# A change to a kernel

A Trainium2 kernel in Tile. Each change is traced through the code before it is run; then its result is given, and at the end why.

## The inputs

From the reference program:

~~~python
D_MODEL = 1024
BATCH = 1
SEQ = 2048
DEPTH = 1
DEC_BATCH = 8
DEC_SEQ = 4
PAST_LEN = 8192
PAGE_SIZE = 128
HEAD_DIM = 64
N_HEADS = 8
ATTN_WIDTH = N_HEADS * HEAD_DIM
POOL_WIDTH = D_MODEL // 2
POOL_WINDOWS = (2, 4, 8, 16)
N_POOL_GROUPS = len(POOL_WINDOWS)
POOL_GROUP = POOL_WIDTH // N_POOL_GROUPS
POOL_HIST = max(POOL_WINDOWS) - 1
D_MIX = ATTN_WIDTH + POOL_WIDTH
PROJ_WIDTH = 3 * ATTN_WIDTH + POOL_WIDTH
DIL_PATTERNS = ((128, 1), (512, 4), (2048, 16))
N_STRIDED = 128
MAX_WINDOW = 2048
Q_BLOCK = 128
D_FF = 2816
CONV_WIDTH = 3
EPS = 1e-6
NEG = -1e30
kernel_name = 'hybrid_dilated_attn_pool_convffn_step'
_drawn_inputs = setup_inputs
def setup_inputs(seed: int = 0) -> dict:
    key = jax.random.key(seed)
    ks = jax.random.split(key, 20)
    f32 = jnp.float32
    wb = min(MAX_WINDOW, PAST_LEN)
    def nrm(k, shape, scale):
        return jax.random.normal(k, shape, f32) * scale
    return {
        'x_prompt': nrm(ks[0], (BATCH, SEQ, D_MODEL), 1.0),
        'x_sample': nrm(ks[1], (DEC_BATCH, DEC_SEQ, D_MODEL), 1.0),
        'cache_k': nrm(ks[2], (DEPTH, DEC_BATCH, wb, N_HEADS, HEAD_DIM), 1.0),
        'cache_v': nrm(ks[3], (DEPTH, DEC_BATCH, wb, N_HEADS, HEAD_DIM), 1.0),
        'state_pool': nrm(ks[4], (DEPTH, DEC_BATCH, POOL_HIST, POOL_WIDTH), 1.0),
        'state_ffn_conv': nrm(ks[5], (DEPTH, DEC_BATCH, CONV_WIDTH - 1, 2 * D_FF), 1.0),
        'g_attn_norm': 1.0 + nrm(ks[6], (DEPTH, D_MODEL), 0.02),
        'w_in': nrm(ks[7], (DEPTH, D_MODEL, PROJ_WIDTH), D_MODEL ** -0.5),
        'g_q': 1.0 + nrm(ks[8], (DEPTH, N_HEADS, HEAD_DIM), 0.02),
        'g_k': 1.0 + nrm(ks[9], (DEPTH, N_HEADS, HEAD_DIM), 0.02),
        'w_pool': nrm(ks[10], (DEPTH, N_POOL_GROUPS, POOL_GROUP, POOL_GROUP), POOL_GROUP ** -0.5),
        'pool_scale': 1.0 + nrm(ks[11], (DEPTH, POOL_WIDTH), 0.02),
        'w_out': nrm(ks[12], (DEPTH, D_MIX, D_MODEL), D_MIX ** -0.5),
        'g_ffn_norm': 1.0 + nrm(ks[13], (DEPTH, D_MODEL), 0.02),
        'w_up': nrm(ks[14], (DEPTH, D_MODEL, 2 * D_FF), D_MODEL ** -0.5),
        'conv_w': nrm(ks[15], (DEPTH, CONV_WIDTH, 2 * D_FF), CONV_WIDTH ** -0.5),
        'conv_b': nrm(ks[16], (DEPTH, 2 * D_FF), 0.02),
        'w_down': nrm(ks[17], (DEPTH, D_FF, D_MODEL), D_FF ** -0.5),
    }
def setup_inputs(seed=0):
    import zlib
    import numpy as np
    out = dict(_drawn_inputs(seed))
    spreads = {}
    factors = {'g_attn_norm': 2.707,
     'g_q': 21.479,
     'g_k': 8.074,
     'pool_scale': 4.819,
     'g_ffn_norm': 7.553,
     'conv_b': 14.396}
    for name, (base, spread) in spreads.items():
        noise = np.random.default_rng([zlib.crc32(name.encode()), seed]).standard_normal(out[name].shape)
        drawn = base * np.exp(spread * noise) if base else spread * noise
        out[name] = __import__('jax').numpy.asarray(drawn.astype(out[name].dtype))
    for name, factor in factors.items():
        out[name] = (out[name] * factor).astype(out[name].dtype)
    return out
~~~

## The kernel

This version passes the check below. Parts that the changes do not touch are left out, as marked.

~~~python
import numpy as np
from contextlib import ExitStack
import concourse.bass as bass
import concourse.tile as tile
from concourse import mybir
from concourse._compat import with_exitstack
from concourse.masks import make_identity
F32 = mybir.dt.float32
F32R = mybir.dt.float32r
AF = mybir.ActivationFunctionType
ALU = mybir.AluOpType
AX = mybir.AxisListType
PSUM = bass.MemoryType.PSUM
DRAM = bass.MemoryType.DRAM
P = 128
S = 2048
DM = 1024
KT = DM // P
H = 8
DH = 64
AW = H * DH
DILS = (1, 4, 16)
SB, SN = 8, 4
NSMP = SB * SN
FF = 2816
NF = FF // P
EPS = 1e-6
BIG = 1e32
CH = 512
NCHUNK = S // CH
OW = 2 * DH + 4
PB = 2 * P
GROUPS = (4, 4, 4, 4, 3, 3)
def f32(ap):
    return ap.bitcast(F32)
@with_exitstack
def kernel_body(ctx, tc, ins, cst, outs):
    nc = tc.nc
    (x_prompt, x_sample, cache_k, cache_v, state_pool, state_ffn_conv, g_attn_norm, w_in, g_q, g_k, w_pool,
     pool_scale, w_out, g_ffn_norm, w_up, conv_w, conv_b, w_down) = ins
    c_base, c_sdist, c_snew, c_wnew, c_icnt = cst
    (y_prompt, y_sample, new_k, new_v, new_pool, new_ffn, new_k_s, new_v_s, new_pool_s, new_ffn_s) = outs
# ... lines 43 to 45 left out
    w_in0, w_out0, w_up0, w_down0 = w_in[0], w_out[0], w_up[0], w_down[0]
# ... lines 47 to 51 left out
    cv = cache_v[0].rearrange("b s h d -> b s (h d)")
    const = ctx.enter_context(tc.tile_pool(name="const", bufs=1))
    dram = ctx.enter_context(tc.tile_pool(name="dram", bufs=1, space=DRAM))
    ident = const.tile([P, P], F32, name="ident")
# ... lines 56 to 64 left out
    pl_hi = dram.tile([AW, S], F32, name="pl_hi")
    pl_lo = dram.tile([AW, S], F32, name="pl_lo")
# ... lines 67 to 69 left out
    o_s = [dram.tile([S, 4, OW], F32, name=f"o_s{p}") for p in range(3)]
    h_s = dram.tile([S, DM], F32, name="h_s")
# ... lines 72 to 79 left out
    def norm_rows(pool, xt, g_bc, bufs, tag="xn"):
        xn = pool.tile([P, DM], F32, tag=tag, name="xn", bufs=bufs)
        ss = pool.tile([P, 1], F32, tag="ss", name="ss", bufs=2)
        nc.scalar.activation(xn, xt, AF.Square, accum_out=ss)
        r = rms_scale(pool, ss, 1, DM)
        if g_bc is None:
            nc.scalar.activation(xn, xt, AF.Copy, scale=r)
        else:
            nc.vector.scalar_tensor_tensor(out=xn, in0=xt, scalar=r, in1=g_bc, op0=ALU.mult, op1=ALU.mult)
        return xn
    def split(hi, lo, src):
        nc.scalar.copy(hi, src)
        nc.vector.tensor_tensor(out=lo, in0=src, in1=f32(hi), op=ALU.subtract)
    def transpose_split(psp, tag, bufs, src, hi, lo, col0=0, cols=P):
        for h in range(2):
            tp = psp.tile([P, 4, P], F32, tag=tag, name="tp", bufs=bufs)
            for k in range(4):
                kk = 4 * h + k
                nc.tensor.transpose(tp[:, k, :], src[:, kk * P:(kk + 1) * P], ident)
            split(hi[:, 4 * h:4 * h + 4, :], lo[:, 4 * h:4 * h + 4, :], tp[:, :, col0:col0 + cols])
    TERMS = ((0, 0), (0, 1), (1, 0))
    class Later:
        def __init__(self):
            self.n, self.due = 0, []
        def after(self, k, fn):
            self.due.append((self.n + k, fn))
        def burst(self):
            self.n += 1
            while True:
                now = [x for x in self.due if x[0] <= self.n]
                if not now:
                    break
                self.due = [x for x in self.due if x[0] > self.n]
                for _, fn in now:
                    fn()
        def flush(self):
# ... lines 116 to 121 stand in the diff
        gcol = p1.tile([P, KT], F32, name="gcol")
        pscale = p1.tile([P, 4], F32, name="pscale")
        icnt = p1.tile([P, 16], F32, name="icnt")
        def load_x(t):
            xt = p1.tile([P, DM], F32, tag="x", name="x", bufs=2)
# ... lines 127 to 132 left out
        def rows_to_cols(dst, src, n):
            row = p1.tile([KT, P], F32, tag="t", name="row", bufs=4)
            nc.sync.dma_start(row[:n], src)
            tp = ps1.tile([P, 4, P], F32, tag="tp", name="tpr", bufs=4)
            nc.tensor.transpose(tp[:, 0, :n], row[:n], ident[:n, :n])
# ... lines 138 to 144 stand in the diff
                raw = p1.tile([P, 2, AW], F32, tag="x", name="raw", bufs=2)
                nc.sync.dma_start(raw, wv[:, k0:k0 + 2, j * AW:(j + 1) * AW])
                for k in (k0, k0 + 1):
                    g = gcol[:, k:k + 1]
                    nc.scalar.activation(W[j][:, 0, k, :], raw[:, k - k0, :], AF.Copy, scale=g)
# ... lines 150 to 163 left out
        tp = ps1.tile([P, 4, P], F32, tag="tp", name="tps", bufs=4)
# ... lines 165 to 173 left out
        later = Later()
        def prep(t):
            xt = first[t] if t in first else load_x(t)
            return norm_rows(p1, xt, None, 1)
        def prep_t(xn):
            xh = p1.tile([P, 2, KT, P], F32R, tag="xh", name="xh", bufs=2)
            transpose_split(ps1, "tp", 4, xn, xh[:, 0], xh[:, 1])
            return xh
        def project(t, j, xh):
            ps = ps1.tile([P, AW], F32, tag="mm", name="ps", bufs=4)
            n = 0
            for k in range(KT):
                for a, b in TERMS:
                    nc.tensor.matmul(ps, xh[:, a, k, :], W[j][:, b, k, :], start=n == 0, stop=n == 3 * KT - 1)
                    n += 1
            (finish_qk if j < 2 else finish_v if j == 2 else finish_u)(t, j, ps)
            later.burst()
        def tp4(src, tag="tp"):
            tp = ps1.tile([P, 4, P], F32, tag=tag, name="tp", bufs=4)
# ... lines 193 to 243 left out
        def mix_group(g, d, n, hi, lo, lag, done=None):
# ... lines 245 to 248 left out
            ps = ps1.tile([P, AW], F32, tag="mm", name="pp", bufs=4)
# ... lines 250 to 268 left out
                    d = p1.tile([P, SB, SN], F32, tag="cv", name="ds", bufs=4)
# ... lines 270 to 293 left out
        def pool_group(t, g, ue):
            c0 = (t - 1) * P
            if True:
                cur = window_sums(ue[:, g], g, lambda x, a, b: x[:, a:b], "cv", [P, 15 + PB], 15 + PB)
                d = p1.tile([P, PB], F32, tag="cv", name="d", bufs=4)
# ... lines 299 to 304 left out
                m = p1.tile([P, 2, PB], F32R, tag="mx", name="mx", bufs=2)
# ... lines 306 to 309 left out
        def store_pool(src, n, dst):
            tp = ps1.tile([P, 4, P], F32, tag="tp", name="tpn", bufs=4)
# ... lines 312 to 315 left out
            nc.sync.dma_start(dst, o[:n])
        xh0 = {t: prep_t(prep(t)) for t in (-1, 0)}
        xn = prep(1)
        for j in range(4):
# ... lines 320 to 348 stand in the diff
            for j in range(4):
                s = conv_b if j == 3 else conv_w[0, j:j + 1]
                row = p2.tile([2 * NF, P], F32, tag="row", name="row", bufs=2)
# ... lines 352 to 354 left out
                nc.vector.tensor_copy(cw[:, j, :], tp[:, 0, :2 * NF])
            stv = state_ffn_conv[0].rearrange("b r c -> (b r) c")
            for j in range(11):
                sf = p2.tile([2 * SB, 4 * P], F32, tag="row", name="sf", bufs=2)
                nc.sync.dma_start(sf, stv[:, j * 4 * P:(j + 1) * 4 * P])
# ... lines 360 to 373 stand in the diff
                if p == 0:
                    nc.sync.dma_start(d, vs.rearrange("(n i) f -> i n f", i=P))
                elif p == 1:
                    for J in range(4):
                        nc.sync.dma_start(d[:, 4 * J:4 * J + 4, :],
                                          vs[J * CH:(J + 1) * CH].rearrange("(i c) f -> i c f", c=4))
                else:
# ... lines 381 to 402 stand in the diff
                hr = slice(half * DH, (half + 1) * DH)
                nc.sync.dma_start(f32(KH[hr]), kT_hi[rows, :])
                nc.sync.dma_start(f32(KL[hr]), kT_lo[rows, :])
            tab = p2.tile([P, 3, 2 * P], F32, tag="tab", name="tab", bufs=2)
            nc.gpsimd.tensor_scalar(out=tab, in0=base, scalar1=2.0 ** -(h + 1), scalar2=None, op0=ALU.mult)
# ... lines 408 to 411 left out
        def views(h, p, idx):
# ... lines 413 to 415 left out
            lo = blk - 1 if blk else 0
# ... lines 417 to 419 left out
        def scores(it):
            h, p, pr = it
# ... lines 422 to 425 left out
            Sp = ps2.tile([P, 2, 2 * P], F32, tag="S", name="Sp", bufs=3)
            Pt = p2.tile([P, 2, 2 * P], F32, tag="P", name="Pt", bufs=4)
# ... lines 428 to 453 left out
        def values(it, res, PT):
            h, p, pr = it
            hp, h2 = divmod(h, 2)
            st, Pt, blocks = res
            if h2 == 0 and pr == 0:
                pair_o[p] = p2.tile([P, 16, OW], F32, tag="O", name="O", bufs=4)
            O = pair_o[p]
# ... lines 461 to 464 left out
            for j, (s, i4, n, b, m) in enumerate(blocks):
                nc.tensor.matmul(Op[:, i4, :], PT[:, j, :], pair_v[hp][p][:, b, v0:v0 + DH + 1],
                                 start=n == 0, stop=n == m - 1)
            o0 = h2 * (DH + 2)
            if pr % 2:
# ... lines 470 to 477 stand in the diff
        for i in range(len(items) + 3):
            if i < len(items):
                h, p, pr = items[i]
                if p == 0 and pr == 3 and h + 1 < H:
# ... lines 482 to 589 stand in the diff
        sdist = p4.tile([NSMP, 3, P], F32, name="sdist")
        nc.sync.dma_start(sdist, c_sdist)
        snew = p4.tile([NSMP, H, SN], F32, name="snew")
        nc.sync.dma_start(snew, c_snew)
        wnew = p4.tile([NSMP, SN], F32, name="wnew")
# ... lines 595 to 616 stand in the diff
            return t
        near = [None]
        def sample_scores(b, n):
            q = sq("qb")
# ... lines 621 to 627 left out
        def sample_new():
            q = sq("qs", NSMP)
            nc.sync.dma_start(q, q_smp)
            for d in range(SN):
                kn = sq("kn", NSMP)
                nc.sync.dma_start(kn, k_smp[:, 3 - d:7 - d, :])
                nc.vector.tensor_tensor(out=kn, in0=kn, in1=q, op=ALU.mult)
                nc.vector.tensor_reduce(out=Tn[:, :, d], in_=heads(kn), axis=AX.X, op=ALU.add)
            nc.vector.tensor_tensor(out=Tn, in0=Tn, in1=snew, op=ALU.add)
        def sample_softmax(h):
# ... lines 638 to 644 stand in the diff
            nc.vector.tensor_reduce(out=m[:, 0:1], in_=Tr.rearrange("p a i -> p (a i)"), axis=AX.X, op=ALU.min)
            nc.vector.tensor_reduce(out=m[:, 1:2], in_=Tn[:, h, :], axis=AX.X, op=ALU.min)
            nc.vector.tensor_tensor(out=m[:, 0:1], in0=m[:, 0:1], in1=m[:, 1:2], op=ALU.min)
            nc.scalar.activation(Tr, Tr, AF.Exp, bias=m[:, 0:1], scale=-1.0, accum_out=m[:, 2:3])
# ... lines 649 to 654 left out
                tq = ps4.tile([P, 3, NSMP], F32, tag="dn", name="tq", bufs=4)
# ... lines 656 to 659 left out
        def sample_values(b, n):
            tot = None
            for p in range(3):
                V = cache_rows(cv, b, n, p, near)
                prod = sq("pv")
                nc.vector.tensor_tensor(out=heads(prod), in0=heads(V),
                                        in1=ST[:, p, :, b, n, None].to_broadcast([P, H, DH]), op=ALU.mult)
                if tot is None:
# ... lines 668 to 675 stand in the diff
                lhs = sel[:, P - 1 - (SN * b + n):2 * P - 1 - (SN * b + n)]
                nc.tensor.matmul(acc, lhs, hi, start=True, stop=False)
                nc.tensor.matmul(acc, lhs, lo, start=False, stop=True)
# ... lines 679 to 692 left out
        fill = [(sample_scores, b, n) for b in range(SB) for n in range(SN)]
# ... lines 694 to 696 left out
        def fill_step():
            while second:
                second.pop(0)()
            if fill:
                f = fill.pop(0)
                g = f[0](*f[1:])
# ... lines 703 to 721 stand in the diff
                ps = ps4.tile([P, CH], F32, tag="up", name="pu", bufs=4)
                i = 0
                for k in range(KT):
                    for a, b in TERMS:
                        nc.tensor.matmul(ps[:, :n], w[:, a, k, :], hs[b][:, k, c0:c0 + n],
                                         start=i == 0, stop=i == 3 * KT - 1)
# ... lines 728 to 738 stand in the diff
            for k in range(4):
                nc.tensor.transpose(tp[:, k, :NSMP], attn_s[:, k * P:(k + 1) * P], ident[:NSMP, :NSMP])
# ... lines 741 to 762 stand in the diff
            spans = [(0, T // 2), (T // 2, T // 2)] if last else [(0, CH)]
            nt = 5 if last else 4
            win = [tau * P for tau in range(4)] + [TM - P]
            def spread(pss, prompt, sample):
                if not last:
                    return [(prompt, pss[0])]
# ... lines 769 to 809 stand in the diff
                return o
# ... lines 811 to 817 stand in the diff
            def down(i0, n, act):
                fin = i0 + n == NF
                for half in range(2):
                    wd = []
                    for k in range(0, n, 2):
                        wd += load_rows(w_down0[:(i0 + n) * P], i0 + k, half)
                    for tau in range(nt):
                        c0 = win[tau]
                        r0 = P - NSMP if tau == 4 else 0
                        ps = ps4.tile([P, CH], F32, tag="dn", name="pd", bufs=4)
# ... lines 828 to 831 left out
                        ysl = ya[tau][r0:P, half * CH:(half + 1) * CH]
                        nc.vector.tensor_tensor(out=ysl, in0=ysl, in1=ps[r0:P], op=ALU.add)
                        if fin and half == 1:
                            if tau == 4:
                                nc.sync.dma_start(ys, ya[tau][r0:P])
                            else:
                                nc.sync.dma_start(y_prompt[0, c * CH + tau * P:c * CH + (tau + 1) * P, :], ya[tau])
            i0 = 0
            pend = None
            for n in GROUPS:
# ... lines 842 to 865 stand in the diff
    diff = qi + P - ki
    ok = (diff >= 0) & (diff <= P)
# ... lines 868 to 883 left out
def kernel(**inputs):
# ... lines 885 to 888 left out
    for name in _INS:
        a = np.ascontiguousarray(inputs[name])
        arrays[f"in_{name}_dram"] = a
        ins.append(nc.dram_tensor(f"in_{name}_dram", a.shape, mybir.dt.from_np(a.dtype), kind="ExternalInput").ap())
    for i, a in enumerate(_constants()):
        arrays[f"const_{i}_dram"] = a
        cst.append(nc.dram_tensor(f"const_{i}_dram", a.shape, F32, kind="ExternalInput").ap())
    for i, shape in enumerate(_OUTS):
        outs.append(nc.dram_tensor(f"out_{i}_dram", shape, F32, kind="ExternalOutput").ap())
# ... lines 898 to 901 left out
~~~

## The check

Each version is built for the chip and then run in the instruction-level simulator with its race detector on. The run must end, and the outputs must be finite and agree with the reference within bounds. A version can fail by a data race, a semaphore race, a deadlock, NaN or inf, wrong values, a read of memory that it has not written, or a refusal by the build. The simulator fills memory that was never written with NaN and refuses most reads of bytes that still belong to an earlier tile. Tile gives a tile its slot at its first write; tiles of one tag take their slots in the order in which the code first writes them, while other ready work may be reordered; a deadlock over slots is found when the kernel is built. The race detector takes semaphore waits and drains, with what follows from them, as order. Queue order serves between TensorE's matmuls and transposes, except in the row-tile case below; on another engine it does not order a compute instruction's write after an earlier compute instruction's read, whatever the distance. It also counts as data races, when nothing orders them, two engines on one PSUM bank and 32-partition quadrant, reads included; two matmuls from different row tiles of one tiling mode into one bank and quadrant; and two Pool instructions in which different Q7 cores both read or both write the same 16 partitions, the cores being counted from each operand's start partition. A wait on an engine's compute instruction covers its earlier compute instructions. Most reads of SBUF or PSUM bytes last written under another tensor's name are refused, padding included.

## Change 1, to the kernel above

~~~diff
--- before.py
+++ after.py
@@ -116,6 +116,8 @@
             while self.due:
                 self.burst()
     with tc.tile_pool(name="p1", bufs=1) as p1, tc.tile_pool(name="ps1", bufs=1, space=PSUM) as ps1:
+        W = [p1.tile([P, 2, KT, AW], F32R, name=f"W{j}") for j in (2, 0, 1, 3)]
+        W = [W[1], W[2], W[0], W[3]]
         g_b = [p1.tile([P, AW], F32, name=f"g_b{j}") for j in range(2)]
         w_pl = p1.tile([P, 2, 4, P], F32R, name="w_pl")
         spT = p1.tile([P, 4, SB * 15], F32, name="spT")
@@ -138,7 +140,6 @@
             nc.vector.tensor_copy(dst, tp[:, 0, :n])
         rows_to_cols(gcol, g_attn_norm.rearrange("l (k p) -> (l k) p", p=P), KT)
         first = {-1: load_x(-1)}
-        W = [p1.tile([P, 2, KT, AW], F32R, name=f"W{j}") for j in range(4)]
         wv = w_in0.rearrange("(k p) f -> p k f", p=P)
         for j in range(4):
             for k0 in range(0, KT, 2):
@@ -320,29 +321,31 @@
             for t in (-1, 0):
                 project(t, j, xh0[t])
         xh = prep_t(xn)
-        for t in range(1, S // P):
-            if t + 1 < S // P:
-                xn = prep(t + 1)
+        NT = S // P
+        for t in range(1, NT - 2):
+            xn = prep(t + 1)
             for j in range(4):
                 project(t, j, xh)
-                if j == 1 and t + 1 < S // P:
+                if j == 1:
                     nxt = prep_t(xn)
             xh = nxt
+        xn = prep(NT - 1)
+        ends = {NT - 2: xh}
+        for t, j in ((0, 0), (0, 1), (1, 0), (1, 1), (0, 3), (1, 3), (0, 2), (1, 2)):
+            if (t, j) == (1, 0):
+                ends[NT - 1] = prep_t(xn)
+            project(NT - 2 + t, j, ends[NT - 2 + t])
         later.flush()
     const2 = ctx.enter_context(tc.tile_pool(name="const2", bufs=1))
     cw = const2.tile([P, 4, 2 * NF], F32, name="cw")
-    stT = const2.tile([P, 2 * NF, 2 * SB], F32, name="stT")
-    carry_f = const2.tile([P, 2 * NF, 18], F32, name="carry_f")
-    pw_ctx = ExitStack()
-    pw = pw_ctx.enter_context(tc.tile_pool(name="pw", bufs=1))
-    wo = [pw.tile([P, 2, KT, CH], F32R, name="wo0"), None]
-    def load_wo(pool, half, raw_pool, raw_tag, raw_bufs):
-        wov = w_out0.rearrange("(k p) f -> p k f", p=P)
-        for k in range(0, KT, 2):
-            raw = raw_pool.tile([P, 2, CH], F32, tag=raw_tag, name="rawo", bufs=raw_bufs)
-            nc.sync.dma_start(raw, wov[:, k:k + 2, half * CH:(half + 1) * CH])
-            split(wo[half][:, 0, k:k + 2], wo[half][:, 1, k:k + 2], raw)
+    stT = const2.tile([P, 2 * NF, 2 * SB + 2], F32, name="stT")
+    TM = CH + NSMP
+    ph = ctx.enter_context(tc.tile_pool(name="ph", bufs=1))
+    def h_tiles():
+        return [ph.tile([P, KT, TM], F32R, tag=f"h{i}", name=f"h{i}", bufs=1) for i in range(2)]
+    wov = w_out0.rearrange("(k p) f -> p k f", p=P)
     with tc.tile_pool(name="p2", bufs=1) as p2, tc.tile_pool(name="ps2", bufs=1, space=PSUM) as ps2:
+        qk_first = p2.tile([P, 3, S], F32R, tag="QK", name="QK", bufs=2)
         base = p2.tile([P, 3, 2 * P], F32, name="base")
         nc.sync.dma_start(base, c_base.rearrange("r p k -> p r k"))
         def parameters():
@@ -360,14 +363,15 @@
                 tp = ps2.tile([P, 4, 2 * SB], F32, tag="PT", name="tps3", bufs=3)
                 for c in range(4):
                     nc.tensor.transpose(tp[:, c, :], sf[:, c * P:(c + 1) * P], ident[:2 * SB, :2 * SB])
-                nc.vector.tensor_copy(stT[:, 4 * j:4 * j + 4, :], tp)
+                nc.vector.tensor_copy(stT[:, 4 * j:4 * j + 4, 0:2 * SB], tp)
+            nc.vector.memset(stT[:, :, 2 * SB:], 0.0)
         evac = [0]
         V = None
         def load_v(hp):
             V = []
             vs = v_s[:, hp * P:(hp + 1) * P]
             for p in range(3):
-                t = p2.tile([P, 16, P + 2], F32, tag="V", name=f"V{p}", bufs=5)
+                t = p2.tile([P, 16, P + 2], F32, tag="V", name=f"V{p}", bufs=4)
                 nc.gpsimd.memset(t[:, :, 0:1], 1.0)
                 nc.gpsimd.memset(t[:, :, P + 1:P + 2], 1.0)
                 d = t[:, :, 1:P + 1]
@@ -381,22 +385,22 @@
                     nc.sync.dma_start(d, vs.rearrange("(i c) f -> i c f", c=16))
                 V.append(t)
             return V
-        def store_o(p, hp, O):
+        def store_o(p, hp, O, half):
             dst = o_s[p][:, hp, :]
+            s = slice(8 * half, 8 * half + 8)
             if p == 0:
-                nc.sync.dma_start(dst.rearrange("(n i) f -> i n f", i=P), O)
+                nc.sync.dma_start(dst.rearrange("(n i) f -> i n f", i=P)[:, s], O[:, s])
             elif p == 1:
-                for J in range(4):
+                for J in (2 * half, 2 * half + 1):
                     nc.sync.dma_start(dst[J * CH:(J + 1) * CH].rearrange("(i c) f -> i c f", c=4),
                                       O[:, 4 * J:4 * J + 4, :])
             else:
-                nc.sync.dma_start(dst.rearrange("(i c) f -> i c f", c=16), O)
+                nc.sync.dma_start(dst.rearrange("(i c) f -> i c f", c=16)[:, s], O[:, s])
         def load_head(h):
             hp, h2 = divmod(h, 2)
             rows = slice(h * DH, (h + 1) * DH)
-            Q = p2.tile([P, S], F32R, tag="Q", name="Q", bufs=2)
-            KH = p2.tile([P, S], F32R, tag="KH", name="KH", bufs=2)
-            KL = p2.tile([P, S], F32R, tag="KL", name="KL", bufs=2)
+            qk = qk_first if h == 0 else p2.tile([P, 3, S], F32R, tag="QK", name="QK", bufs=2)
+            Q, KH, KL = (qk[:, i, :] for i in range(3))
             nc.sync.dma_start(f32(Q[0:DH]), qT_hi[rows, :])
             nc.sync.dma_start(f32(Q[DH:P]), qT_lo[rows, :])
             for half in range(2):
@@ -470,8 +474,9 @@
                 nc.scalar.copy(O[:, 2 * pr - 2:2 * pr + 2, o0:o0 + DH + 1], Op)
             if pr % 4 == 3:
                 nc.gpsimd.tensor_copy(O[:, 2 * pr - 6:2 * pr + 2, o0 + DH + 1], st)
-            if h2 == 1 and pr == 7:
-                store_o(p, hp, O)
+            if h2 == 1 and pr % 4 == 3:
+                store_o(p, hp, O, pr // 4)
+        wo0 = h_tiles()
         load_head(0)
         items = [(h, p, pr) for h in range(H) for p in range(3) for pr in range(8)]
         res, PTs = {}, {}
@@ -482,108 +487,134 @@
                     load_head(h + 1)
                 if (h, p, pr) == (1, 1, 0):
                     parameters()
-                if (h, p, pr) == (5, 1, 0):
-                    load_wo(pw, 0, p2, "T4", 2)
+                if (h, p) == (6, 1) and pr % 2 == 0:
+                    raw = p2.tile([P, 2, CH], F32, tag="raw", name="rawo", bufs=1)
+                    nc.sync.dma_start(raw, wov[:, pr:pr + 2, 0:CH])
+                    split(wo0[0][:, pr:pr + 2, 0:CH], wo0[1][:, pr:pr + 2, 0:CH], raw)
                 res[i] = scores(items[i])
             if 0 <= i - 2 < len(items):
                 PTs[i - 2] = turn(items[i - 2], res[i - 2])
             if 0 <= i - 3 < len(items):
                 values(items[i - 3], res.pop(i - 3), PTs.pop(i - 3))
-    with tc.tile_pool(name="p3", bufs=1) as p3, tc.tile_pool(name="ps3", bufs=1, space=PSUM) as ps3:
-        wo[1] = p3.tile([P, 2, KT, CH], F32R, name="wo1")
-        g_ffn_b = p3.tile([P, DM], F32, name="g_ffn_b")
+    with tc.tile_pool(name="p4", bufs=1) as p4, tc.tile_pool(name="ps4", bufs=1, space=PSUM) as ps4:
+        later = Later()
+        def raw_tile():
+            return p4.tile([P, KT, P], F32, tag="raw", name="raw", bufs=3)
+        def w_tile():
+            return p4.tile([P, 2, KT, P], F32R, tag="w", name="w", bufs=6)
+        def sq(name, rows=P, dt=F32):
+            return p4.tile([rows, AW], dt, tag="sq", name=name, bufs=8)
+        def load_rows(view, k0, half):
+            raw = raw_tile().rearrange("p (a k) f -> p a (k f)", a=2)
+            n = min(2, view.shape[0] // P - k0)
+            nc.sync.dma_start(raw[:, :n], view[k0 * P:(k0 + n) * P, half * CH:(half + 1) * CH]
+                              .rearrange("(k p) f -> p k f", p=P))
+            w = w_tile().rearrange("p a (b k) f -> p a b (k f)", b=2)
+            split(w[:, 0, :n], w[:, 1, :n], raw[:, :n])
+            return [w[:, :, i, :] for i in range(n)]
+        def load_pool(c):
+            mB = p4.tile([P, 2, 4, TM], F32R, tag="act", name="mB", bufs=2)
+            for i, src in enumerate((pl_hi, pl_lo)):
+                nc.sync.dma_start(f32(mB[:, i, :, 0:CH]), src.rearrange("(g p) t -> p g t", p=P)
+                                  [:, :, c * CH:(c + 1) * CH])
+            return mB
+        mBs = {0: load_pool(0)}
+        g_ffn_b = p4.tile([P, DM], F32, name="g_ffn_b")
         nc.sync.dma_start(g_ffn_b, g_ffn_norm.to_broadcast([P, DM]))
-        load_wo(p3, 1, p3, "raw", 3)
-        def merge(r0):
-            Om = p3.tile([P, 3, 4, OW], F32, tag="om", name="om", bufs=2)
+        wo = [[[wo0[b][:, k, 0:CH] for b in range(2)] for k in range(KT)], []]
+        for k in range(0, KT, 2):
+            wo[1] += [[w[:, b, :] for b in range(2)] for w in load_rows(w_out0, k, 1)]
+        def merge(t):
+            r0 = t * P
+            Om = []
             for p in range(3):
-                nc.sync.dma_start(Om[:, p], o_s[p][r0:r0 + P])
-            M, E, F, R = (p3.tile([P, 3, 4, 2], F32, tag=t, name=t, bufs=2) for t in ("M", "E", "F", "R"))
-            mT = Om[:, :, :, DH + 1::DH + 2]
-            lT = Om[:, :, :, 0:2 * DH + 3:2 * DH + 2]
-            nc.vector.tensor_tensor(out=M[:, 0], in0=mT[:, 0], in1=mT[:, 1], op=ALU.min)
-            nc.vector.tensor_tensor(out=M[:, 0], in0=M[:, 0], in1=mT[:, 2], op=ALU.min)
+                o = p4.tile([P, 4, OW], F32, tag="ex", name="om", bufs=5)
+                nc.sync.dma_start(o, o_s[p][r0:r0 + P])
+                Om.append(o)
+            M, E, F, R = (p4.tile([P, 3, 4, 2], F32, tag=t, name=t, bufs=2) for t in ("M", "E", "F", "R"))
+            mT = [o[:, :, DH + 1::DH + 2] for o in Om]
+            lT = [o[:, :, 0:2 * DH + 3:2 * DH + 2] for o in Om]
+            nc.vector.tensor_tensor(out=M[:, 0], in0=mT[0], in1=mT[1], op=ALU.min)
+            nc.vector.tensor_tensor(out=M[:, 0], in0=M[:, 0], in1=mT[2], op=ALU.min)
             for p in range(3):
-                nc.vector.tensor_tensor(out=E[:, p], in0=mT[:, p], in1=M[:, 0], op=ALU.subtract)
+                nc.vector.tensor_tensor(out=E[:, p], in0=mT[p], in1=M[:, 0], op=ALU.subtract)
             nc.scalar.activation(E, E, AF.Exp, scale=-1.0)
-            nc.vector.tensor_tensor(out=F, in0=E, in1=lT, op=ALU.mult)
+            for p in range(3):
+                nc.vector.tensor_tensor(out=F[:, p], in0=E[:, p], in1=lT[p], op=ALU.mult)
             nc.vector.tensor_tensor(out=M[:, 0], in0=F[:, 0], in1=F[:, 1], op=ALU.add)
             nc.vector.tensor_tensor(out=M[:, 0], in0=M[:, 0], in1=F[:, 2], op=ALU.add)
             nc.vector.reciprocal(R[:, 0], M[:, 0])
             for p in range(3):
                 nc.vector.tensor_tensor(out=E[:, p], in0=E[:, p], in1=R[:, 0], op=ALU.mult)
-            at = p3.tile([P, AW], F32, tag="at", name="at", bufs=2)
-            t2 = p3.tile([P, AW], F32, tag="t2", name="t2", bufs=2)
+            at = p4.tile([P, AW], F32, tag="cv", name="at", bufs=4)
+            t2 = p4.tile([P, AW], F32, tag="cv", name="t2", bufs=4)
             for p in range(3):
                 d = at if p == 0 else t2
                 for h2 in range(2):
                     nc.vector.tensor_tensor(
                         out=d.rearrange("p (a b d) -> p a b d", b=2, d=DH)[:, :, h2, :],
-                        in0=Om[:, p, :, 1 + h2 * (DH + 1):1 + h2 * (DH + 1) + DH],
+                        in0=Om[p][:, :, 1 + h2 * (DH + 1):1 + h2 * (DH + 1) + DH],
                         in1=E[:, p, :, h2, None].to_broadcast([P, 4, DH]), op=ALU.mult)
                 if p:
                     nc.vector.tensor_tensor(out=at, in0=at, in1=t2, op=ALU.add)
             return at
         def merge_t(at):
-            tp = ps3.tile([P, 4, P], F32, tag="tp", name="tpa", bufs=4)
+            tp = ps4.tile([P, 4, P], F32, tag="dn", name="tpa", bufs=4)
             for k in range(4):
                 nc.tensor.transpose(tp[:, k, :], at[:, k * P:(k + 1) * P], ident)
-            mA = p3.tile([P, 2, 4, P], F32R, tag="mA", name="mA", bufs=2)
-            split(mA[:, 0], mA[:, 1], tp)
-            return mA
-        def load_pool(c):
-            mB = p3.tile([P, 2, 4, CH], F32R, tag="mB", name="mB", bufs=2)
-            for i, src in enumerate((pl_hi, pl_lo)):
-                nc.sync.dma_start(f32(mB[:, i]), src.rearrange("(g p) t -> p g t", p=P)[:, :, c * CH:(c + 1) * CH])
-            return mB
+            hi, lo = (sq(n, dt=F32R).rearrange("p (k t) -> p k t", k=4) for n in ("mh", "ml"))
+            split(hi, lo, tp)
+            return hi, lo
         def load_res(t):
-            y = p3.tile([P, DM], F32, tag="y", name="y", bufs=3)
+            y = p4.tile([P, DM], F32, tag="ya", name="ya", bufs=5)
             nc.sync.dma_start(y, xp[t * P:(t + 1) * P, :])
             return y
-        def out_half(t, half, mA, mB, y):
-            ps = ps3.tile([P, CH], F32, tag="mm", name="po", bufs=4)
-            i = 0
+        def out_part(ps, part, t, half):
             c0 = t % 4 * P
-            for k in list(range(4, KT)) + list(range(4)):
-                for a, b in TERMS:
-                    lhs = mA[:, a, k, :] if k < 4 else mB[:, a, k - 4, c0:c0 + P]
-                    nc.tensor.matmul(ps, lhs, wo[half][:, b, k, :], start=i == 0, stop=i == 3 * KT - 1)
-                    i += 1
-            ysl = y[:, half * CH:(half + 1) * CH]
-            nc.vector.tensor_tensor(out=ysl, in0=ysl, in1=ps, op=ALU.add)
+            for k in range(4):
+                for i, (a, b) in enumerate(TERMS):
+                    lhs = mBs[t // 4][:, a, k, c0:c0 + P] if part == 0 else mAs[t][a][:, k, :]
+                    nc.tensor.matmul(ps, lhs, wo[half][k + 4 * (1 - part)][b], start=part == 0 and k == 0 and i == 0,
+                                     stop=part == 1 and k == 3 and i == 2)
+            later.burst()
         def turn_norm(t, xn):
-            hn = p3.tile([P, 2, KT, P], F32R, tag="hn", name="hn", bufs=2)
-            transpose_split(ps3, "tp", 4, xn, hn[:, 0], hn[:, 1])
+            hn = w_tile()
+            transpose_split(ps4, "dn", 4, xn, hn[:, 0], hn[:, 1])
             for i, dst in enumerate((hn_hi, hn_lo)):
                 nc.sync.dma_start(dst.rearrange("(k p) t -> p k t", p=P)[:, :, t * P:(t + 1) * P], f32(hn[:, i]))
         NT = S // P
-        mBs = {0: load_pool(0)}
-        ys_ = {0: load_res(0)}
-        mA = merge_t(merge(0))
-        pend = None
-        for t in range(NT):
-            c = t // 4
-            if t % 4 == 1 and c + 1 < NCHUNK:
+        res, mAs, ats = {}, {}, {}
+        groups = [tuple(range(4))] + [(t, t + 1) for t in range(4, NT, 2)]
+        for t in groups[0]:
+            res[t] = load_res(t)
+            ats[t] = merge(t)
+        for gi, grp in enumerate(groups):
+            c = grp[0] // 4
+            if grp[0] % 4 == 0 and c + 1 < NCHUNK:
                 mBs[c + 1] = load_pool(c + 1)
-            y = ys_.pop(t)
-            at = None
-            if t + 1 < NT:
-                ys_[t + 1] = load_res(t + 1)
-                at = merge((t + 1) * P)
-            out_half(t, 0, mA, mBs[c], y)
-            if pend:
-                turn_norm(*pend)
-            nxt = merge_t(at) if at is not None else None
-            out_half(t, 1, mA, mBs[c], y)
-            nc.sync.dma_start(h_s[t * P:(t + 1) * P, :], y)
-            pend = (t, norm_rows(p3, y, g_ffn_b, 2))
-            mA = nxt
-        turn_norm(*pend)
-    pw_ctx.close()
-    with tc.tile_pool(name="p4", bufs=1) as p4, tc.tile_pool(name="ps4", bufs=1, space=PSUM) as ps4:
-        nc.vector.memset(carry_f, 0.0)
+            nxt = groups[gi + 1] if gi + 1 < len(groups) else ()
+            for half in range(2):
+                pss = {}
+                for t in grp:
+                    pss[t] = ps4.tile([P, CH], F32, tag="up", name="po", bufs=4)
+                    out_part(pss[t], 0, t, half)
+                for i, t in enumerate(grp):
+                    if t in ats:
+                        mAs[t] = merge_t(ats.pop(t))
+                    out_part(pss[t], 1, t, half)
+                    ysl = res[t][:, half * CH:(half + 1) * CH]
+                    nc.vector.tensor_tensor(out=ysl, in0=ysl, in1=pss[t], op=ALU.add)
+                    if half == (1 if gi == 0 else 0) and i < len(nxt):
+                        n = nxt[i]
+                        res[n] = load_res(n)
+                        ats[n] = merge(n)
+                        later.after(2, lambda n=n: mAs.update({n: merge_t(ats.pop(n))}) if n in ats else None)
+                    if half == 1:
+                        y = res.pop(t)
+                        nc.sync.dma_start(h_s[t * P:(t + 1) * P, :], y)
+                        xn = norm_rows(p4, y, g_ffn_b, 3, tag="raw")
+                        later.after(3, lambda t=t, xn=xn: turn_norm(t, xn))
         wuv = w_up0.rearrange("(k p) f -> p k f", p=P)
-        TM = CH + NSMP
         ST = p4.tile([P, 3, H, SB, SN], F32, name="ST")
         STf = ST.rearrange("p a h b n -> p a h (b n)")
         attn_s = p4.tile([NSMP, AW], F32, name="attn_s")
@@ -595,22 +626,20 @@
         nc.sync.dma_start(wnew, c_wnew)
         pn = p4.tile([NSMP, H, SN], F32, name="pn")
         rL = p4.tile([NSMP, H], F32, name="rL")
-        sel32 = p4.tile([P, 2 * P], F32, tag="sq", name="sel32", bufs=5)
+        sel32 = sq("sel32")
         sel = p4.tile([P, 2 * P], F32R, name="sel")
         nc.vector.memset(sel32, 0.0)
         nc.vector.memset(sel32[:, P - 1:P], 1.0)
-        nc.vector.tensor_copy(sel, sel32)
+        nc.vector.tensor_copy(sel, sel32[:, 0:2 * P])
         def heads(ap):
             return ap.rearrange("p (h d) -> p h d", d=DH)
-        def sq(name, rows=P, bufs=5):
-            return p4.tile([rows, AW], F32, tag="sq", name=name, bufs=bufs)
         def cache_rows(c, b, n, p, near):
             if p == 0:
                 if n == 0:
                     near[0] = p4.tile([P, AW], F32, tag="near", name="near", bufs=1)
                     nc.sync.dma_start(near[0], c[b, S - P:S, :])
                 return near[0]
-            t = p4.tile([P, AW], F32, tag="far", name="far", bufs=3)
+            t = sq("far")
             src = c[b, S - 4 * P:S, :].rearrange("(i n) f -> n i f", n=4) if p == 1 else \
                 c[b].rearrange("(i n) f -> n i f", n=16)
             nc.sync.dma_start(t, src[n])
@@ -638,7 +667,7 @@
             tp = ps4.tile([P, 4, P], F32, tag="dn", name="tps", bufs=4)
             for p in range(3):
                 nc.tensor.transpose(tp[:NSMP, p, :], STf[:, p, h, :], ident)
-            Tr = p4.tile([NSMP, 3, P], F32, tag="sq", name="Tr", bufs=5)
+            Tr = sq("Tr", NSMP)[:, 0:3 * P].rearrange("p (a i) -> p a i", a=3)
             nc.vector.scalar_tensor_tensor(out=Tr, in0=sdist, scalar=2.0 ** -(h + 1), in1=tp[:NSMP, 0:3, :],
                                            op0=ALU.mult, op1=ALU.add)
             m = p4.tile([NSMP, 4], F32, tag="sm", name="sm", bufs=2)
@@ -668,8 +697,7 @@
                     tot = prod
                 else:
                     nc.vector.tensor_tensor(out=tot, in0=tot, in1=prod, op=ALU.add)
-            hi = p4.tile([P, AW], F32R, tag="sq", name="shi", bufs=5)
-            lo = p4.tile([P, AW], F32R, tag="sq", name="slo", bufs=5)
+            hi, lo = sq("shi", dt=F32R), sq("slo", dt=F32R)
             split(hi, lo, tot)
             def total():
                 acc = ps4.tile([P, AW], F32, tag="dn", name="sacc", bufs=4)
@@ -703,19 +731,11 @@
                 if g:
                     second.append(g)
         def load_cols(c0):
-            raw = p4.tile([P, KT, P], F32, tag="raw", name="raw", bufs=3)
+            raw = raw_tile()
             nc.sync.dma_start(raw, wuv[:, :, c0:c0 + P])
-            w = p4.tile([P, 2, KT, P], F32R, tag="w", name="wu", bufs=6)
+            w = w_tile()
             split(w[:, 0], w[:, 1], raw)
             return w
-        def load_rows(view, k0, half):
-            raw = p4.tile([P, 2, CH], F32, tag="raw", name="raw", bufs=3)
-            n = min(2, view.shape[0] // P - k0)
-            nc.sync.dma_start(raw[:, :n], view[k0 * P:(k0 + n) * P, half * CH:(half + 1) * CH]
-                              .rearrange("(k p) f -> p k f", p=P))
-            w = p4.tile([P, 2, 2, CH], F32R, tag="w", name="wd", bufs=6)
-            split(w[:, 0, :n], w[:, 1, :n], raw[:, :n])
-            return [w[:, :, i, :] for i in range(n)]
         def up_proj(w, hs, spans):
             res = []
             for c0, n in spans:
@@ -728,11 +748,13 @@
                         i += 1
                 res.append(ps)
             return res
-        def sample_rows(hs):
-            y = p4.tile([P, DM], F32, tag="ya", name="ya", bufs=5)
+        hs_s = p4.tile([P, 2, KT, NSMP], F32R, name="hs_s")
+        smp = {}
+        def sample_mix():
+            y = smp["y"] = p4.tile([P, DM], F32, tag="ya", name="ya", bufs=5)
             nc.vector.memset(y[0:P - NSMP], 0.0)
             nc.sync.dma_start(y[P - NSMP:P], xs)
-            mx = p4.tile([P, 2, KT, P], F32R, tag="w", name="mx", bufs=6)
+            mx = smp["mx"] = w_tile()
             nc.vector.memset(f32(mx[:, :, :, 0:P - NSMP]), 0.0)
             c0 = P - NSMP
             tp = ps4.tile([P, 4, P], F32, tag="dn", name="tpa", bufs=4)
@@ -741,22 +763,35 @@
             split(mx[:, 0, 0:4, c0:], mx[:, 1, 0:4, c0:], tp[:, :, :NSMP])
             for a in range(2):
                 nc.vector.tensor_copy(mx[:, a, 4:8, c0:], f32(mix_s[:, a]))
-            for half in range(2):
-                ps = ps4.tile([P, CH], F32, tag="dn", name="po", bufs=4)
-                i = 0
-                for k0 in range(0, KT, 2):
-                    w = load_rows(w_out0, k0, half)
-                    for k in (k0, k0 + 1):
-                        for a, b in TERMS:
-                            nc.tensor.matmul(ps, mx[:, a, k, :], w[k - k0][:, b, :], start=i == 0, stop=i == 3 * KT - 1)
-                            i += 1
-                ysl = y[c0:P, half * CH:(half + 1) * CH]
-                nc.vector.tensor_tensor(out=ysl, in0=ysl, in1=ps[c0:P], op=ALU.add)
-            g_b2 = p4.tile([P, DM], F32, tag="raw", name="g_b2", bufs=3)
-            nc.sync.dma_start(g_b2, g_ffn_norm.to_broadcast([P, DM]))
-            xn = norm_rows(p4, y, g_b2, 3, tag="raw")
-            transpose_split(ps4, "dn", 4, xn, hs[0][:, :, CH:TM], hs[1][:, :, CH:TM], col0=c0, cols=NSMP)
-            return y
+        def sample_proj(half, k0):
+            if k0 == 0:
+                smp["ps"] = ps4.tile([P, CH], F32, tag="dn", name="po", bufs=4)
+            ps, mx, y = smp["ps"], smp["mx"], smp["y"]
+            w = load_rows(w_out0, k0, half)
+            def products():
+                for k in (k0, k0 + 1):
+                    for i, (a, b) in enumerate(TERMS):
+                        nc.tensor.matmul(ps, mx[:, a, k, :], w[k - k0][:, b, :], start=k == 0 and i == 0,
+                                         stop=k == KT - 1 and i == 2)
+                if k0 == KT - 2:
+                    ysl = y[P - NSMP:P, half * CH:(half + 1) * CH]
+                    nc.vector.tensor_tensor(out=ysl, in0=ysl, in1=ps[P - NSMP:P], op=ALU.add)
+            return products
+        def sample_norm():
+            xn = norm_rows(p4, smp["y"], g_ffn_b, 3, tag="raw")
+            return lambda: transpose_split(ps4, "dn", 4, xn, hs_s[:, 0], hs_s[:, 1], col0=P - NSMP, cols=NSMP)
+        fill += [(sample_mix,)] + [(sample_proj, h, k) for h in range(2) for k in range(0, KT, 2)] + [(sample_norm,)]
+        def store_ffn_state():
+            nfo = new_ffn[0, 0]
+            nfs = new_ffn_s[0].rearrange("b r c -> (b r) c")
+            for j in range(11):
+                tp = ps4.tile([P, 4, P], F32, tag="dn", name="tpf", bufs=4)
+                for k in range(4):
+                    nc.tensor.transpose(tp[:18, k, :], stT[:, 4 * j + k, :], ident)
+                o = p4.tile([18, 4 * P], F32, tag="cv", name="nfo", bufs=4)
+                nc.vector.tensor_copy(o, tp[:18])
+                nc.sync.dma_start(nfs[:, j * 4 * P:(j + 1) * 4 * P], o[0:16])
+                nc.sync.dma_start(nfo[:, j * 4 * P:(j + 1) * 4 * P], o[16:18])
         for c in range(NCHUNK):
             last = c == NCHUNK - 1
             T = TM if last else CH
@@ -769,41 +804,47 @@
                 h = T // 2
                 return [(prompt[:, 0:h], pss[0][:, :h]), (prompt[:, h:CH], pss[1][:, :CH - h]),
                         (sample, pss[1][:, CH - h:h].rearrange("p (b n) -> p b n", n=SN))]
-            hs = [p4.tile([P, KT, TM], F32R, tag=f"h{i}", name=f"h{i}", bufs=1) for i in range(2)]
+            first = {ct: load_cols(ct * P) for ct in (0, NF)}
+            hs = h_tiles()
             for i, src in enumerate((hn_hi, hn_lo)):
                 for k in range(0, KT, 4):
                     nc.sync.dma_start(f32(hs[i][:, k:k + 4, 0:CH]), src.rearrange("(k p) t -> p k t", p=P)
                                       [:, k:k + 4, c * CH:(c + 1) * CH])
             ya = []
-            for tau in range(4):
-                y = p4.tile([P, DM], F32, tag="ya", name="ya", bufs=5)
-                nc.sync.dma_start(y, h_s[c * CH + tau * P:c * CH + (tau + 1) * P, :])
-                ya.append(y)
+            def load_h():
+                for tau in range(4):
+                    y = p4.tile([P, DM], F32, tag="ya", name="ya", bufs=5)
+                    nc.sync.dma_start(y, h_s[c * CH + tau * P:c * CH + (tau + 1) * P, :])
+                    ya.append(y)
+                if last:
+                    ya.append(smp["y"])
             if last:
                 while fill or second:
                     fill_step()
-                ya.append(sample_rows(hs))
+                nc.scalar.copy(hs[0][:, :, CH:TM], f32(hs_s[:, 0]))
+                nc.vector.tensor_copy(hs[1][:, :, CH:TM], f32(hs_s[:, 1]))
             def conv_tile(ct):
-                w = load_cols(ct * P)
+                w = first.pop(ct) if ct in first else load_cols(ct * P)
                 pss = up_proj(w, hs, spans)
-                ex = p4.tile([P, 2 + CH], F32, tag="ex", name="ex", bufs=3)
-                nc.vector.tensor_copy(ex[:, 0:2], carry_f[:, ct, 16:18])
+                later.burst()
+                ex = p4.tile([P, 2 + CH], F32, tag="ex", name="ex", bufs=5)
+                nc.vector.tensor_copy(ex[:, 0:2], stT[:, ct, 16:18])
                 es = None
                 if last:
                     es = p4.tile([P, SB, 6], F32, tag="es", name="es", bufs=2)
-                    nc.vector.tensor_copy(es[:, :, 0:2], stT[:, ct, :].rearrange("p (b r) -> p b r", r=2))
+                    nc.vector.tensor_copy(es[:, :, 0:2], stT[:, ct, 0:16].rearrange("p (b r) -> p b r", r=2))
+                o = p4.tile([P, TM], F32, tag="cv", name="cv", bufs=4)
+                osm = o[:, CH:TM].rearrange("p (b n) -> p b n", n=SN)
                 for d, s in spread(pss, ex[:, 2:2 + CH], es[:, :, 2:6] if last else None):
                     nc.scalar.copy(d, s)
-                nc.vector.tensor_copy(carry_f[:, ct, 16:18], ex[:, CH:CH + 2])
-                o = p4.tile([P, TM], F32, tag="cv", name="cv", bufs=5)
+                for d, s in spread(pss, o[:, 0:CH], osm):
+                    nc.scalar.activation(d, s, AF.Identity, bias=cw[:, 3, ct:ct + 1], scale=cw[:, 2, ct:ct + 1])
+                nc.vector.tensor_copy(stT[:, ct, 16:18], ex[:, CH:CH + 2])
                 pieces = [(o[:, 0:CH], [ex[:, j:j + CH] for j in range(3)])]
                 if last:
-                    nc.vector.tensor_copy(carry_f[:, ct, 0:16].rearrange("p (b r) -> p b r", r=2), es[:, :, 4:6])
-                    pieces.append((o[:, CH:TM].rearrange("p (b n) -> p b n", n=SN),
-                                   [es[:, :, j:j + SN] for j in range(3)]))
+                    nc.vector.tensor_copy(stT[:, ct, 0:16].rearrange("p (b r) -> p b r", r=2), es[:, :, 4:6])
+                    pieces.append((osm, [es[:, :, j:j + SN] for j in range(3)]))
                 for d, e in pieces:
-                    nc.vector.tensor_scalar(out=d, in0=e[2], scalar1=cw[:, 2, ct:ct + 1], scalar2=cw[:, 3, ct:ct + 1],
-                                            op0=ALU.mult, op1=ALU.add)
                     for j in (1, 0):
                         nc.vector.scalar_tensor_tensor(out=d, in0=e[j], scalar=cw[:, j, ct:ct + 1], in1=d,
                                                        op0=ALU.mult, op1=ALU.add)
@@ -811,7 +852,7 @@
             def up_pair(i, slot, act):
                 gt = conv_tile(i)
                 vt = conv_tile(NF + i)
-                sg = p4.tile([P, TM], F32, tag="cv", name="sg", bufs=5)
+                sg = p4.tile([P, TM], F32, tag="cv", name="sg", bufs=4)
                 nc.scalar.activation(sg[:, :T], gt[:, :T], AF.Silu)
                 nc.vector.tensor_tensor(out=vt[:, :T], in0=vt[:, :T], in1=sg[:, :T], op=ALU.mult)
                 split(act[:, 0, slot, :T], act[:, 1, slot, :T], vt[:, :T])
@@ -842,24 +883,18 @@
                 act = p4.tile([P, 2, 4, TM], F32R, tag="act", name="act", bufs=2)
                 for s in range(n):
                     up_pair(i0 + s, s, act)
-                    if s == 0 and pend:
+                    if i0 + s == 0:
+                        load_h()
+                    if s == (0 if i0 + n < NF else n - 1) and pend:
                         down(*pend)
                     fill_step()
                     if s == 1:
                         fill_step()
                 pend = (i0, n, act)
                 i0 += n
+            if last:
+                store_ffn_state()
             down(*pend)
-        nfo = new_ffn[0, 0]
-        nfs = new_ffn_s[0].rearrange("b r c -> (b r) c")
-        for j in range(11):
-            tp = ps4.tile([P, 4, P], F32, tag="dn", name="tpf", bufs=4)
-            for k in range(4):
-                nc.tensor.transpose(tp[:18, k, :], carry_f[:, 4 * j + k, :], ident)
-            o = p4.tile([18, 4 * P], F32, tag="cv", name="nfo", bufs=5)
-            nc.vector.tensor_copy(o, tp[:18])
-            nc.sync.dma_start(nfs[:, j * 4 * P:(j + 1) * 4 * P], o[0:16])
-            nc.sync.dma_start(nfo[:, j * 4 * P:(j + 1) * 4 * P], o[16:18])
 def _constants():
     qi = np.arange(P)[:, None]
     ki = np.arange(2 * P)[None, :]
~~~

### Trace

1. The diff in order.
   - The W tiles are created first, with their order permuted.
   - The last two phase-1 tiles are projected in the order q, k, q, k, u, u, v, v.
   - `carry_f` is folded into `stT` (18 columns). `pw` is replaced by `ph`, tags `h0`/`h1`.
   - In p2: one `QK` tile, V with 4 bufs, halved `store_o`, and `wo0` loaded at head 6.
   - p3 is merged into p4, using tags `act`, `ex`, `cv`, `sq`, `w`, `raw`, `ya` and banks `dn`/`up`.
   - Groups of 4 then 2 tiles run with `Later`.
   - The sample projection becomes fill steps, and `hs_s` is added.
   - `first` prefetch and `load_h` are added. The conv start moves to ScalarE. One `down` moves, and the state store runs before the last `down`.

2. W. The names are 2, 0, 1, 3, and `[W[1], W[2], W[0], W[3]]` restores W0, W1, W2, W3. Indices are right.

3. Phase-1 tail. The loop ends at t=13 with `xh` holding tile 14, then `prep(15)` runs. `ends[15]` takes the other `xh` slot once tile 13 is projected. All eight (t, j) pairs occur, and each j sees 14 before 15. The bodies of `finish_*` are left out, so their tag pressure cannot be traced.

4. `stT`. Does anything read columns 16:18 unwritten? `parameters()` copies 0:16 and runs `memset(stT[:, :, 2 * SB:], 0.0)`, so chunk 0 gets zero history. In the last chunk `es` reads 0:16 before `es[:, :, 4:6]` overwrites it. `store_ffn_state` follows all 44 conv tiles, and its transpose gives 18 rows by 128. Written throughout.

5. p2. `QK` holds the same three rows of S in two slots. `load_head(h + 1)` needs the slot of h-1, whose scores are finished by then. Is V with 4 slots circular? A new pair's second and third tiles wait for the present pair's first and second. Those readers depend on no new V. Space per partition: +34816 (h) -32768 (pw) +4096 (raw) -8192 (T4) -8320 (V) +352 -3168, a decrease.

6. `store_o`. At pr=3, `O` columns 0..7 are filled by the copies at pr=1 and 3 and by the gpsimd copy. At pr=7, columns 8..15 are. For p=1 the halves take J=0,1 and J=2,3. All 132 fields are covered by both heads. Sound.

7. `wo0`. pr=0,2,4,6 at (6,1) fill k=0..7, columns 0:CH, and only those are read. The chunk's `hs` reuses `h0`/`h1` after the last output product. Each `hs` column read has been written: 0:CH by DMA, CH:TM by the two copies in the last chunk. `hs_s` itself comes from `sample_norm`, and `while fill or second` finishes it.

8. Output arithmetic. Part 0 uses `wo[half][k + 4]` with pool rows, part 1 uses `wo[half][k]` with attention rows. Start is only at part 0, k=0, i=0; stop is at part 1, k=3, i=2. The four open groups have four `up` tiles, so each has its own bank and no start clears another's bits. That is the zero-region rule of the Trainium skill's PSUM page. `up` 4 and `dn` 4 make 8 banks.

9. `cv`, four slots, in the first four merges. at0, t2, at1, t2, then at2, t2, at3 leave at0..at3 held, and t2 of merge 3 needs a fifth. Is this a deadlock? at0 is released by the transposes in `merge_t(0)`. They need at0 and a `dn` bank, and neither of these depends on merge 3. This other ready work can be scheduled while that write waits, and no later `cv` tile precedes the release. It resolves, though it is the tightest ordering.

10. `sq`, eight slots. Group 0 holds 4×2. Tile 4's transpose is due two bursts after t=0 in half 1, at t=2, when the pair of tile 0 is finished. Tile 5's falls at t=3, after tile 1. Later groups hold 4 tiles, again eight.

11. `raw`, three slots. In half 1 of group 0, xn0, xn1, xn2 are held. The burst of t=3's `out_part` fires xn0's turn before xn3 is written. After tile 15 two are held, and the third slot serves `load_cols` until the conv bursts release them. `turn_norm` of 14 and 15 is traced in chunk 0, before chunk 3 reads `hn_hi`.

12. `w`, six slots. `wo[1]` holds four and hn uses two. Later `mx`, one sample w and two `wd` make four. This leaves room.

13. `ya`, five slots. y0..y3 plus y4; y5 follows y0's store and norm. Later, four rows plus `smp["y"]`. `act`: `load_pool(2)` waits for mB0, whose reads ended with group 0. `ex`: three per merge, free after the multiplies. In conv, gt, vt and sg use three of four `cv` slots.

14. Sample steps. `second` is drained before each next fill item, so half 0's products precede the new `smp["ps"]`. `total()` of the last value step precedes `sample_mix`. `ps` stays open in its own `dn` bank. The `sq` views for `Tr` and sel have matching shapes. In `load_rows`, [P,8,128] viewed as [P,2,512] holds the same 4096 bytes.

15. Conv. ACTIVATE Identity with pointer scale and bias computes scale·x + bias, as the Trainium skill's ScalarE page gives it; PSUM is a legal input. With `last`, halves of 272 give prompt 272+240 and sample 32. `stT` 16:18 is read into `ex` before being rewritten. Deferring `down` to s=2 in the final group keeps only two `act` tiles.

16. p4 space. raw 12288, w 49152, sq 16384, act 34816, g_ffn_b 4096, ex 10560, M/E/F/R 768, cv 8704, ya 20480, ST 3072, attn_s 2048, sdist 1536, small constants about 450, sel 1024, hs_s 2048, near 2048, es 384: about 169900. h 34816, stT 3168, cw 704, ident 512, mix_s about 1024 bring it to about 210100 of about 212800. Some tiles in left-out lines are not counted; about 2.7 KB remains for them.

17. Weighing. No printed line yields a fault. The riskiest access is the fifth `cv` demand of merge 3, closed by `nc.tensor.transpose(tp[:, k, :], at[:, k * P:(k + 1) * P], ident)` releasing at0 independently. Tight space and the hidden finishers remain as doubt. The forecast is that the version passes.

Verdict before the run: it passes the check (chance of passing: 77 in 100).

### Result

The version passed the check.

## Why change 1 passed

A near version produced NaN or inf:

~~~text
NonfiniteError: hn_lo_83 has 131072 nan elements, 50%
~~~

From that version to this one (the hunks that bear on the fault; 11 others are left out):

~~~diff
--- before.py
+++ after.py
@@ -577,29 +585,29 @@
         NT = S // P
         res, mAs, ats = {}, {}, {}
-        for t in (0, 1):
+        groups = [tuple(range(4))] + [(t, t + 1) for t in range(4, NT, 2)]
+        for t in groups[0]:
             res[t] = load_res(t)
             ats[t] = merge(t)
-        for t0 in range(0, NT, 2):
-            pair = (t0, t0 + 1)
-            c = t0 // 4
-            if t0 % 4 == 0 and c + 1 < NCHUNK:
+        for gi, grp in enumerate(groups):
+            c = grp[0] // 4
+            if grp[0] % 4 == 0 and c + 1 < NCHUNK:
                 mBs[c + 1] = load_pool(c + 1)
+            nxt = groups[gi + 1] if gi + 1 < len(groups) else ()
             for half in range(2):
                 pss = {}
-                for t in pair:
+                for t in grp:
                     pss[t] = ps4.tile([P, CH], F32, tag="up", name="po", bufs=4)
                     out_part(pss[t], 0, t, half)
-                if half == 0 and t0 == 0:
-                    for t in pair:
+                for i, t in enumerate(grp):
+                    if t in ats:
                         mAs[t] = merge_t(ats.pop(t))
-                for t in pair:
                     out_part(pss[t], 1, t, half)
                     ysl = res[t][:, half * CH:(half + 1) * CH]
                     nc.vector.tensor_tensor(out=ysl, in0=ysl, in1=pss[t], op=ALU.add)
-                    n = t + 2
-                    if half == 0 and n < NT:
+                    if half == (1 if gi == 0 else 0) and i < len(nxt):
+                        n = nxt[i]
                         res[n] = load_res(n)
                         ats[n] = merge(n)
-                        later.after(2, lambda n=n: mAs.update({n: merge_t(ats.pop(n))}))
+                        later.after(2, lambda n=n: mAs.update({n: merge_t(ats.pop(n))}) if n in ats else None)
                     if half == 1:
                         y = res.pop(t)
@@ -803,17 +812,20 @@
                                       [:, k:k + 4, c * CH:(c + 1) * CH])
             ya = []
-            for tau in range(4):
-                y = p4.tile([P, DM], F32, tag="ya", name="ya", bufs=5)
-                nc.sync.dma_start(y, h_s[c * CH + tau * P:c * CH + (tau + 1) * P, :])
-                ya.append(y)
+            def load_h():
+                for tau in range(4):
+                    y = p4.tile([P, DM], F32, tag="ya", name="ya", bufs=5)
+                    nc.sync.dma_start(y, h_s[c * CH + tau * P:c * CH + (tau + 1) * P, :])
+                    ya.append(y)
+                if last:
+                    ya.append(smp["y"])
             if last:
                 while fill or second:
                     fill_step()
-                ya.append(smp["y"])
                 nc.scalar.copy(hs[0][:, :, CH:TM], f32(hs_s[:, 0]))
                 nc.vector.tensor_copy(hs[1][:, :, CH:TM], f32(hs_s[:, 1]))
             def conv_tile(ct):
-                w = load_cols(ct * P)
+                w = first.pop(ct) if ct in first else load_cols(ct * P)
                 pss = up_proj(w, hs, spans)
+                later.burst()
                 ex = p4.tile([P, 2 + CH], F32, tag="ex", name="ex", bufs=5)
                 nc.vector.tensor_copy(ex[:, 0:2], stT[:, ct, 16:18])
~~~

The easiest break is the deferred transposes of phase-3 tiles 14 and 15. `turn_norm` writes `hn_hi` and `hn_lo` only when a burst reaches its count. If tile 14's last product makes burst n, its turn is due at n+3. Tile 15's product makes n+1, so its turn is due at n+4. No `out_part` follows.

In this version `later.burst()` in `conv_tile` supplies the rest. Chunk 0's first conv tile makes n+2, the second n+3 (tile 14) and the third n+4 (tile 15). Chunk 3 reads both only much later.

The near version lacks that line, and no flush is printed after the groups. Its last pair sets the same counts, so neither closure runs and columns 14·128 to 2047 stay unwritten. One load in chunk 3 covers 128·4·512 = 262144 elements. The two missing tiles are 128·4·256 = 131072 of them, exactly the message's count and 50%. The message does not name the load; the count points to chunk 3.

The deciding rule comes from the code: a `Later` closure runs only if enough bursts or a flush follow. The check's NaN fill exposes the omission.

On a chip. No chip run of this version is shown, and a pass in the simulator leaves that open.

The trace in hindsight. The forecast was right. Step 11 decided it: it leaves two norms pending after tile 15, has the conv bursts release them, and places both turns in chunk 0 before chunk 3 reads. 

Step 17 ranked the fifth `cv` demand as riskiest, while the near run failed on the turns of step 11. The pass settles that demand, the `raw`, `w`, `sq` and `ya` slot counts, and that the space fits; it does not confirm the total of about 210100 bytes in step 16, which left some unprinted tiles uncounted. Step 3 could not trace `finish_*`; the pass settles that tail for the checker only.

To carry over. When work is deferred by a burst count, count the bursts left after the last registration and find the line that supplies them before the deferred result is read. Do this especially where a final flush is dropped and the tail is left to the next phase.
